# A change to a kernel

A Trainium2 kernel in Tile. Each change is traced through the code before it is run; then its result is given, and at the end why.

## The inputs

From the reference program:

~~~python
D_MODEL = 1024
BATCH = 1
SEQ = 1024
DEPTH = 1
DEC_BATCH = 8
DEC_SEQ = 8
PAST_LEN = 1024
PAGE_SIZE = 128
HEAD_DIM = 64
N_HEADS = D_MODEL // HEAD_DIM
N_KV_HEADS = 4
GQA_GROUP = N_HEADS // N_KV_HEADS
ATTN_W = N_HEADS * HEAD_DIM
KV_W = N_KV_HEADS * HEAD_DIM
WINDOW = 128
BLOCK = 128
CHUNK = 128
GMLP_CH = 128
GMLP_GROUPS = 6
GMLP_W = GMLP_GROUPS * GMLP_CH
D_FF = 2816
CONV_W = 3
EPS = 1e-5
NEG = -1e30
IN_SIZES = (ATTN_W, KV_W, KV_W, GMLP_W, GMLP_W, D_MODEL, D_MODEL)
IN_COLS = ATTN_W + 2 * KV_W + 2 * GMLP_W + 2 * D_MODEL
kernel_name = 'hybrid_swa_sink_gmlp_convffn_step'
_drawn_inputs = setup_inputs
def setup_inputs(seed: int = 0) -> dict:
    key = jax.random.key(seed)
    ks = jax.random.split(key, 24)
    f32 = jnp.float32
    def nrm(k, shape, scale):
        return jax.random.normal(k, shape, f32) * scale
    win_buf = min(WINDOW, PAST_LEN)
    return {
        'x_prompt': nrm(ks[0], (BATCH, SEQ, D_MODEL), 1.0),
        'x_sample': nrm(ks[1], (DEC_BATCH, DEC_SEQ, D_MODEL), 1.0),
        'cache_win_k': nrm(ks[2], (DEPTH, DEC_BATCH, win_buf, N_KV_HEADS, HEAD_DIM), 1.0),
        'cache_win_v': nrm(ks[3], (DEPTH, DEC_BATCH, win_buf, N_KV_HEADS, HEAD_DIM), 1.0),
        'state_conv': nrm(ks[4], (DEPTH, DEC_BATCH, CONV_W - 1, 2 * D_FF), 1.0),
        'norm_mix': 1.0 + nrm(ks[5], (DEPTH, D_MODEL), 0.02),
        'w_in': nrm(ks[6], (DEPTH, D_MODEL, IN_COLS), D_MODEL ** -0.5),
        'sinks': nrm(ks[7], (DEPTH, N_HEADS), 1.0),
        'gmlp_ln_g': 1.0 + nrm(ks[8], (DEPTH, GMLP_W), 0.02),
        'gmlp_ln_b': nrm(ks[9], (DEPTH, GMLP_W), 0.02),
        'gmlp_ws': nrm(ks[10], (DEPTH, GMLP_GROUPS, CHUNK, CHUNK), CHUNK ** -0.5),
        'gmlp_bs': 1.0 + nrm(ks[11], (DEPTH, GMLP_GROUPS, CHUNK), 0.05),
        'w_branch_attn': nrm(ks[12], (DEPTH, ATTN_W, D_MODEL), ATTN_W ** -0.5),
        'w_branch_gmlp': nrm(ks[13], (DEPTH, GMLP_W, D_MODEL), GMLP_W ** -0.5),
        'w_out': nrm(ks[14], (DEPTH, D_MODEL, D_MODEL), D_MODEL ** -0.5),
        'norm_ffn': 1.0 + nrm(ks[15], (DEPTH, D_MODEL), 0.02),
        'w_up': nrm(ks[16], (DEPTH, D_MODEL, 2 * D_FF), D_MODEL ** -0.5),
        'conv_w': nrm(ks[17], (DEPTH, CONV_W, 2 * D_FF), CONV_W ** -0.5),
        'conv_b': nrm(ks[18], (DEPTH, 2 * D_FF), 0.02),
        'w_down': nrm(ks[19], (DEPTH, D_FF, D_MODEL), D_FF ** -0.5),
        'norm_final': 1.0 + nrm(ks[20], (D_MODEL,), 0.02),
    }
def setup_inputs(seed=0):
    import zlib
    import numpy as np
    out = dict(_drawn_inputs(seed))
    spreads = {}
    factors = {'sinks': 24.316,
     'gmlp_ln_g': 24.417,
     'gmlp_ln_b': 24.312,
     'gmlp_bs': 3.139,
     'norm_ffn': 2.866,
     'conv_b': 3.838,
     'norm_final': 25.734}
    for name, (base, spread) in spreads.items():
        noise = np.random.default_rng([zlib.crc32(name.encode()), seed]).standard_normal(out[name].shape)
        drawn = base * np.exp(spread * noise) if base else spread * noise
        out[name] = __import__('jax').numpy.asarray(drawn.astype(out[name].dtype))
    for name, factor in factors.items():
        out[name] = (out[name] * factor).astype(out[name].dtype)
    return out
~~~

## The kernel

This version passes the check below. Parts that the changes do not touch are left out, as marked.

~~~python
from contextlib import ExitStack
import concourse.bass as bass
import concourse.tile as tile
from concourse import mybir
F32 = mybir.dt.float32
F32R = mybir.dt.float32r
I32 = mybir.dt.int32
AF = mybir.ActivationFunctionType
ALU = mybir.AluOpType
AX = mybir.AxisListType
PSUM = bass.MemoryType.PSUM
DRAM = bass.MemoryType.DRAM
P = 128
D = 1024
KD = 8
NS = 64
NPR = 1024
T = NS + NPR
HT = T // 2
NKV = 4
NH = 16
NG = 6
GW = 768
# ... lines 24 to 28 left out
def layer(tc, a):
    nc = tc.nc
    V, S, G, PE = nc.vector, nc.scalar, nc.gpsimd, nc.tensor
    def split(hi, lo, src, pin=False):
        for x in (S.copy(hi, src), V.tensor_sub(lo, src, hi.bitcast(F32))):
            if pin:
                tc.keep_in_program_order(x)
    def scale_split(hi, lo, src, by):
        S.activation(hi, src, AF.Copy, scale=by)
        V.scalar_tensor_tensor(lo, src, by, hi.bitcast(F32), ALU.mult, ALU.subtract)
    with ExitStack() as top:
        dram = top.enter_context(tc.tile_pool(name="dram", bufs=1, space=DRAM))
        x1d = [dram.tile([P, T], F32, name=f"x1d_{c}") for c in range(KD)]
        zd = [[dram.tile([P, 594], F32, name=f"zd_{f}_{e}") for e in range(2)] for f in range(FEW)]
        td = [dram.tile([P, 7, HT], F32, name=f"td_{i}") for i in range(NFF // 2)]
        cst = top.enter_context(tc.tile_pool(name="cst", bufs=1))
# ... lines 45 to 51 left out
        S.copy(warm, eps)
        gains = cst.tile([P, 3, KD], F32, name="c_gains")
        nc.scalar.dma_start(gains, a["gains"])
        ones = cst.tile([P, P], F32, name="c_ones")
        V.memset(ones, 1.0)
        ident = cst.tile([P, P], F32, name="c_ident")
        class Weights:
            def __init__(self, pool, raws, slots):
                self.pool, self.raws = pool, raws
                self.rings, self.n_slot, self.left = [(pool, slots)], 0, None
# ... lines 62 to 68 stand in the diff
            def add_pair(self, a_, b_, spread=False):
                if spread:
                    self.in_place.add(len(self.items))
                self.units += [(len(self.items), j) for j in (SPREAD if spread else range(7))]
                self.items.append(((a_, b_), KD, None))
            def add_own(self, load, src):
                self.units.append((len(self.items), "own"))
                self.items.append(((load,), 4, src))
            def add_pre(self, src, k):
                self.units.append((len(self.items), "pre"))
                self.items.append(((None,), k, src))
            def slot(self, pairs=False):
                rings = self.rings if pairs else self.rings[:1]
                at = self.n_slot % sum(n for _, n in rings) if pairs else 0
# ... lines 83 to 87 left out
            def half(self, pairs):
                if self.left is None or self.left[0] != pairs:
# ... lines 90 to 92 left out
                _, h, l = self.left
# ... lines 94 to 100 left out
                    t = self.pool.tile([P, KD, P], F32, name="wraw", bufs=self.raws)[:, 0:k]
                self.last = nc.sync.dma_start(t, src)
                return t
            def load(self, upto):
                while self.loaded < min(upto, len(self.items)):
                    srcs, k, _ = self.items[self.loaded]
                    ts = []
                    if srcs[0] is None:
                        srcs = ()
                    elif callable(srcs[0]):
                        ts.append(srcs[0]())
                        srcs = ()
                    for src in srcs:
                        t = self.pool.tile([P, KD, P], F32, name="wraw", bufs=self.raws)
                        self.last = nc.sync.dma_start(t[:, 0:k, :], src[:, 0:k, :])
                        ts.append(t)
                    self.raw[self.loaded] = ts
                    self.loaded += 1
            def start(self, places):
                for i, place in enumerate(places):
                    self.raw[i] = [self.pool.tile([P, KD, P], F32, name="wraw", bufs=self.raws)]
                self.loaded = self.emitted = self.used = len(places)
                self.first = places
            def load_part(self, i, lo, hi):
                self.last = nc.sync.dma_start(self.raw[i][0][:, lo:hi], self.items[i][0][0][:, lo:hi])
            def split_part(self, i, lo, hi):
                h, l = self.first[i]
                split(h[:, lo:hi], l[:, lo:hi], self.raw[i][0][:, lo:hi])
                if hi == KD:
                    self.raw.pop(i)
            def total(self, name):
                if name not in self.sums:
                    ta, tb = self.raw[self.units[self.emitted][0]]
# ... lines 134 to 136 left out
                    if name in ("s2", "s4") and self.units[self.emitted][0] in self.in_place:
                        t = x
                    else:
                        t = self.sm.tile([P, 4, P], F32, name="ws", bufs=2)
# ... lines 141 to 143 left out
            def emit(self, upto):
                while self.emitted < min(upto, len(self.units)):
                    i, j = self.units[self.emitted]
                    _, k, dest = self.items[i]
                    if j not in ("own", "pre") and dest and not dest[0]():
                        break
                    self.load(i + 1)
                    t = self.raw[i][0] if j != "pre" else None
                    if j == "pre":
                        h, l = self.slot() if k > 4 else self.half(True)
                        for e, to in enumerate((h, l)):
                            self.last = nc.sync.dma_start(to[:, 0:k].bitcast(F32), dest[:, e])
                    elif j == "own":
                        h, l = self.half(False)
                        split(h, l, dest(t))
# ... lines 159 to 164 stand in the diff
                        split(h[:, 0:k], l[:, 0:k], t[:, 0:k, :])
                    else:
                        h, l = self.half(j != "half")
                        src = t[:, 0:k, :]
                        if j != "half":
                            tb = self.raw[i][1]
                            src = (lambda: t[:, 0:4], lambda: self.total("s1"),
                                   lambda: self.total("s2"), lambda: self.total("s4"),
                                   lambda: self.total("s3"), lambda: t[:, 4:8],
                                   lambda: tb[:, 4:8])[j]()
                        split(h, l, src)
                    self.made[self.emitted] = (h, l)
                    self.emitted += 1
                    if self.emitted == len(self.units) or self.units[self.emitted][0] != i:
                        self.raw.pop(i)
                        self.sums = {}
            def get(self, ahead=1, loads=3):
# ... lines 182 to 189 left out
                return self.made.pop(u)
        def mm3(ps, chunks, w, hs, k0, k1, nk):
            wh, wl = w
            for k in range(k0, k1):
                ah, al = hs[k]
                for i, (u, v) in enumerate(((wh, ah), (wh, al), (wl, ah))):
                    for lo, c0, c1 in chunks:
                        PE.matmul(ps[:, lo:lo + c1 - c0], u[:, k, :], v[:, c0:c1],
                                  start=(k == 0 and i == 0), stop=(k == nk - 1 and i == 2))
        W = Weights(top.enter_context(tc.tile_pool(name="wp", bufs=2)), 4, 4)
        W.sm = top.enter_context(tc.tile_pool(name="sm", bufs=2))
# ... lines 201 to 203 left out
        def right(stack, name, bufs=1):
            return stack.enter_context(tc.tile_pool(name=name, bufs=bufs, side="right", reuse_waits="tile"))
        def combine(t4, b11, b12, b21, b22, eng=G):
            eng.tensor_sub(t4[:, 0], b11, b12)
            eng.tensor_sub(t4[:, 2], b22, b12)
            V.scalar_tensor_tensor(t4[:, 1], t4[:, 2], -1.0, b11, ALU.mult, ALU.subtract)
            V.scalar_tensor_tensor(t4[:, 3], t4[:, 1], -1.0, b21, ALU.mult, ALU.subtract)
        def wt(i):
            return a["wt"][i].rearrange("p (k c) -> p k c", c=P)
        class Chain:
            def __init__(self, g, tx, ps, keeps, places, spread=False):
                self.g, self.n2, self.tx = g, (288, 256)[g], tx[g]
                self.ps, self.keeps, self.places, self.spread = ps, keeps, places, spread
                self.bank, self.kept = {}, {}
            def keep(self, name, src, by=1.0):
# ... lines 219 to 221 left out
                else:
                    S.activation(t, src, AF.Copy, scale=by)
                self.kept[name] = t
            def put(self, e, half, op, x, y):
                for to, lo, hi in self.places(e, half):
                    op(to, pick(x, to, lo, hi), pick(y, to, lo, hi))
            def product(self, j, w):
# ... lines 229 to 231 left out
                first = name not in self.bank
                if first:
                    self.bank[name] = self.ps.tile([P, 512], F32, name="st")[:, :self.n2]
                ps = self.bank[name]
                wh, wl = w
                for kk in range(4):
                    th, tl = (x[:, (0, 1, 2, 6, 3, 5, 4)[j]] for x in self.tx[kk])
                    for i, (u, v) in enumerate(((wh, th), (wh, tl), (wl, th))):
                        PE.matmul(ps, u[:, kk, :], v, start=first and kk + i == 0,
                                  stop=kk == 3 and i == 2, skip_group_check=True)
# ... lines 242 to 246 left out
                elif j == 2:
                    self.keep("u", ps)
                    if self.spread:
                        G.tensor_sub(kept["n"], kept["n"], kept["u"])
                        self.put(1, 1, G.tensor_sub, kept["n"], kept["5"])
                elif j == 3:
                    self.put(0, 1, V.tensor_add, kept["u"], ps)
                elif j == 4:
                    self.keep("n", ps, -1.0)
                    if not self.spread:
                        self.put(1, 1, G.tensor_sub, kept["n"], kept["5"])
                elif j == 5:
                    self.put(0, 0, V.tensor_add, kept["1"], ps)
                elif self.spread:
                    for to, lo, hi in self.places(1, 0):
                        V.scalar_tensor_tensor(to, pick(ps, to, lo, hi), -1.0, pick(kept["u"], to, lo, hi),
                                               ALU.mult, ALU.subtract)
                else:
                    for to, lo, hi in self.places(1, 0):
                        S.activation(to, pick(ps, to, lo, hi), AF.Copy, scale=-1.0)
# ... lines 267 to 269 left out
        groups = [dict(g=0, n=576, off=0, soff=NS, base=192, mbase=448, blk0=0,
                       chunks=[(192, 0, 320), (512, 320, 576)],
                       toks=[("s", 0), *((i, NS + P * i) for i in range(4))]),
                  dict(g=1, n=512, off=576, soff=0, base=0, mbase=0, blk0=4,
                       chunks=[(0, 0, 512)], toks=[(4 + i, P * i) for i in range(4)])]
# ... lines 275 to 278 left out
        vsd = dr("vsd", [NS, 256])
        qsd = dr("qsd", [P, KD, NS])
# ... lines 281 to 283 left out
        vd = [dr(f"vd{i}", [P, NKV, P]) for i in range(7)]
        v3d = dr("v3d", [P, 256])
        dvd = [None, *(dr(f"dvd{i}", [P, NKV, P]) for i in range(1, 8))]
        gvd = {name: dr(f"gvd{name}", [P, GW]) for gr in groups for name, _ in gr["toks"]}
        vnd = [dr(f"vnd{gr['g']}", [P, NG, len(gr["toks"]), P]) for gr in groups]
        t1d = [dr(f"t1d{kk}", [P, 7, 256]) for kk in range(4)]
        sd_ = [[dr(f"sd{g}{c}", [P, n]) for c in range(NG)] for g, n in ((0, 576), (1, 512))]
        msd = [dr(f"msd{c}", [P, 576]) for c in range(KD)]
        upd = [[dr(f"upd{f}_{j}", [P, 2, 4, P]) for j in range(7)] for f in range(NPRE)]
# ... lines 293 to 298 left out
        with ExitStack() as ph1:
            c1 = ph1.enter_context(tc.tile_pool(name="c1", bufs=1))
# ... lines 301 to 305 left out
            def stage(n):
                return stg.tile([P, 576], F32, name="stg")[:, :n]
            late = {}
            def load_late():
# ... lines 310 to 316 left out
                w2 = c1.tile([NS, NG, NS], F32, name="c_wss")
                w2r = stg.tile([P, 576], F32, name="stg")[:NS, :NG * NS]
                nc.sync.dma_start(w2r, a["wss"])
                m2 = stg.tile([P, 576], F32, name="stg")[:NS, :NG * NS].bitcast(I32)
# ... lines 321 to 325 left out
            wide = {}
            def dest256(key, half):
                def ready():
                    return "pool" in wide and (key[1] == 0 or "again" in wide)
                def go():
                    if half == 0:
                        wide[key] = tuple(wide["pool"].tile([P, KD, 256], F32R, name=x, bufs=2)
                                          for x in ("w2h", "w2l"))
                    h, l = wide[key]
# ... lines 335 to 337 left out
            for key in (("gv", 0, 0), ("gv", 0, 1), ("v", 0), ("gv", 0, 2), ("gv", 1, 0), ("gv", 1, 1)):
                for i in range(2):
                    W.add(wt(V0 + i if key[0] == "v" else GV0 + 2 * key[2] + i), KD, dest256(key, i))
            for (kind, c, d), gs in seq:
                W.add_pair(wt(a_tiles[kind][0] + c), wt(a_tiles[kind][1] + d), len(gs) == 1)
            for c in range(8):
                W.add(a["wpb"][c].rearrange("p (k c) -> p k c", c=P), NG)
            for at in (PA0, PA0, WO0, WO0):
                for c in range(8):
                    W.add(wt(at + c), KD)
            order = [*range(FEW, 9), 0, *range(9, 15), 1, *range(15, NFF), 2]
            for f in range(NPRE):
                for j in SPREAD:
                    W.add_pre(upd[f][j], 4)
            early = set(range(NPRE, FEW))
            for f in [*range(NPRE, FEW), *order]:
                W.add_pair(wt(UP0 + f), wt(UP0 + NFF + f), f in early)
# ... lines 355 to 360 left out
            def dn_unit(j, i):
                wp_, wq = wt(DN0 + half_p[i]), wt(DN0 + half_q[i])
                def a22():
                    t = own_tile("a22", i)
                    W.last = nc.sync.dma_start(t, wq[:, 4:8])
                    return t
                def first(t):
                    V.tensor_add(own_tile("s3", i), t[:, 0:4], t[:, 4:8])
                    return t[:, 0:4]
                def add(to, x, y):
                    tc.keep_in_program_order(V.tensor_add(to, x, y))
                    return to
                none = lambda: None
                return {5: (lambda: W.raw_part(wq[:, 0:4]), lambda t: t),
                        0: (lambda: W.raw_part(wp_), first),
# ... lines 376 to 378 left out
                        1: (lambda: W.raw_part(wp_[:, 4:8]), lambda t: add(t, t, own["a22", i])),
                        3: (lambda: W.raw_part(wq[:, 0:4]), lambda t: add(t, t, own["s2", i]))}[j]
            for j in DN_ORDER:
                for i in range(NFF // 2):
                    W.add_own(*dn_unit(j, i))
            rstg = [c1.tile([P, len(gr["toks"])], F32, name=f"rst{gr['g']}") for gr in groups]
            lnst = c1.tile([P, 9, 3, 6], F32, name="lnst")
            pso = ExitStack()
            psa = pso.enter_context(tc.tile_pool(name="psa", bufs=7, space=PSUM))
            def bank():
                return psa.tile([P, 512], F32, name="st")
# ... lines 390 to 397 stand in the diff
                acc, n, toks = rsg[g], groups[g]["n"], groups[g]["toks"]
                for lo, hi in ((0, 320), (320, n)) if g == 0 else ((0, n),):
                    ps = bank()
                    for i, (name, at) in enumerate(toks):
                        m = NS if name == "s" else P
                        if lo <= at < hi:
                            PE.matmul(ps[:, at - lo:at - lo + m], rstg[g][0:m, i:i + 1].to_broadcast([m, P]),
                                      ident[0:m, 0:m], start=True, stop=True)
                    S.copy(acc[:, lo:hi], ps[:, 0:hi - lo])
            pa0, hs0o, th0, xro = ExitStack(), ExitStack(), ExitStack(), ExitStack()
            gvp = pa0.enter_context(tc.tile_pool(name="gvp", bufs=4))
            hp1 = pa0.enter_context(tc.tile_pool(name="hs1", bufs=1))
            wide["pool"] = pa0.enter_context(tc.tile_pool(name="wide", bufs=2))
            hp0 = right(hs0o, "hs0")
            rsg = [pool.tile([P, gr["n"]], F32, name=f"rs{gr['g']}") for gr, pool in zip(groups, (c1, hp1))]
            hs = [[], []]
            def h_of(g, k, x):
                n = groups[g]["n"]
                hh, hl = ((hp0, hp1)[g].tile([P, n], F32R, name=f"h{y}{k}") for y in "hl")
                for s in (slice(0, 320), slice(320, n)) if k == g == 0 else (slice(0, n),):
                    scale_split(hh[:, s], hl[:, s], x[:, s], gains[:, 0, k:k + 1])
                hs[g].append((hh, hl))
            def mm_tok(ps, g, lo, w, k):
                (ah, al), (wh, wl) = hs[g][k], w
# ... lines 422 to 456 stand in the diff
                if key in (("v", 1), ("gv", 1, 2)):
                    wide[key] = wide[key[0], 0, *key[2:]]
# ... lines 459 to 471 stand in the diff
            for _ in range(9):
                PE.matmul(idle[:, 0:P], ones, ones, start=True, stop=True)
            xk = [hp0.tile([P, 576], F32, name=f"x{k}") for k in range(KD)]
            places = [dest256(("gv", 0, 0), i)[1]() for i in range(2)]
            W.start([p[2:] for p in places])
            toks0 = groups[0]["toks"]
            nc.sync.dma_start(xk[0][:, 0:320], a["xt"][0:P, 0:320])
            for x, parts in enumerate((((0, 0, 2), (1, 0, 2)), (), ((0, 2, 4), (1, 2, 4)),
                                       ((0, 4, KD),), ((1, 4, KD),), (), (), ())):
                for part in parts:
                    W.load_part(*part)
                if x:
                    dma = load_x(groups[0], x, xk[x])
                else:
                    nc.sync.dma_start(xk[0][:, 320:576], a["xt"][0:P, 320:576])
            ps5 = [bank()[:, :256] for _ in toks0]
            for k, x in enumerate(xk):
                for part in ([(0, 0, 2), (1, 0, 2)], [], [(0, 2, 4), (1, 2, 4)], [],
                             [(0, 4, KD), (1, 4, KD)], [], [], [])[k]:
                    W.split_part(*part)
                h_of(0, k, x)
                for kx in () if k == 0 else (0, 1) if k == 1 else (k,):
                    for i, (_, lo) in enumerate(toks0):
                        mm_tok(ps5[i], 0, lo, wide["gv", 0, 0], kx)
# ... lines 496 to 501 stand in the diff
            with tc.issue_after(dma.ins):
                load_late()
            def first_out():
                stats_tok(0)
                for i in range(len(toks0)):
                    gv_out(0, i, 0, ps5[i])
            def x_job(k):
                def go():
                    x = stage(512)
# ... lines 511 to 519 left out
            tokens(0, ("gv", 0, 1), lambda i, ps: gv_out(0, i, 1, ps), jobs, first_out)
            tokens(0, ("v", 0), lambda i, ps: v_out(0, i, ps), jobs)
            stats_all(0)
            tokens(0, ("gv", 0, 2), lambda i, ps: gv_out(0, i, 2, ps), jobs)
# ... lines 524 to 533 left out
            def sums_of(g, kk):
                x_in(4 * g + kk + 1)
                n2, x = groups[g]["n"] // 2, xin.pop(4 * g + kk)
                for e in range(2):
                    k = kk + 4 * e
                    V.scalar_tensor_tensor(x[:, e], x[:, e], gains[:, 0, k:k + 1], rsg[g], ALU.mult, ALU.mult)
# ... lines 540 to 542 left out
            def t0_job(kk):
                def go():
                    first, t4, rest = sums_of(0, kk)
                    txa[0][kk] = th, tl = tuple(t0h.tile([P, 7, 288], F32R, name=f"t{y}{kk}") for y in "hl")
                    split(th[:, 0], tl[:, 0], first)
                    split(th[:, 1:5], tl[:, 1:5], t4)
                    split(th[:, 5:7], tl[:, 5:7], rest)
                return go
            def t1_job(kk):
                def go():
                    first, t4, rest = sums_of(1, kk)
                    nc.sync.dma_start(t1d[kk][:, 0], first)
# ... lines 555 to 561 left out
            wide["again"] = True
            W.emit(W.used + 2)
            for p3 in (2, 0, 1):
                tokens(1, ("gv", 1, p3), lambda i, ps: gv_out(1, i, p3, ps), jobs)
# ... lines 566 to 575 left out
            def t1_load(i):
                if i < len(t1_list):
                    kk, lo, hi = t1_list[i]
                    x = t1_raw[i] = stage(512).rearrange("p (h c) -> p h c", h=2)[:, :hi - lo]
                    nc.sync.dma_start(x, t1d[kk][:, lo:hi])
            def t1_split(i):
                def go():
                    kk, lo, hi = t1_list[i]
                    th, tl = (t[:, lo:hi] for t in txa[1][kk])
                    x = t1_raw.pop(i)
                    tc.keep_in_program_order(S.copy(th, x))
                    V.tensor_sub(tl, x, th.bitcast(F32))
                    t1_load(i + 3)
                return go
            t1_all = [t1_split(i) for i in range(len(t1_list))]
            jobs = [lambda: [t1_load(i) for i in range(3)], none, none] + [
                lambda i=i: [go() for go in t1_all[i:i + 2]] for i in (0, 2)] + t1_all[4:]
            lno = ExitStack()
            def ln_scale(g):
# ... lines 595 to 602 stand in the diff
            def ln_job(g, i):
                def go():
                    if "lnp" not in late:
                        lnp = late["lnp"] = poola("ln", 1, lno)
                        for x in ("lng", "lnb"):
                            late[x] = lnp.tile([P, GW], F32, name=x)
# ... lines 609 to 631 stand in the diff
                lno.close()
                mp = late["mp"] = poola("mix", 1, mxo)
                for x in ("wst", "bsb"):
                    late[x] = mp.tile([P, NG, P], F32, name=x)
                    nc.sync.dma_start(late[x], a[x])
                G.affine_select(late["wst"], late["wst"], [[0, NG], [1, P]], ALU.is_ge, 0.0, base=0,
                                channel_multiplier=-1)
            def mix_samples():
                mp = late["mp"]
                late["sm"] = mp.tile([P, NG, NS], F32, name="sm")
                ps = psa.tile([P, 512], F32, name="mx", bufs=1)
                for c in range(NG):
                    if c % 3 == 0:
                        v = stage(3 * P)[:NS].rearrange("p (c k) -> p c k", c=3)
                        nc.sync.dma_start(v, vnd[0][0:NS, c:c + 3, 0])
                    PE.matmul(ps[:, NS * c:NS * c + NS], v[:, c % 3], late["wss"][:, c, :], start=True, stop=True)
                V.tensor_add(late["sm"].rearrange("p c (b t) -> p c b t", t=8),
                             ps[:, 0:NG * NS].rearrange("p (c b t) -> p c b t", c=NG, t=8),
                             late["bsb"][:, :, None, 0:8].to_broadcast([P, NG, 8, 8]))
            mixin = {}
            def mix_load(i):
                if i < 2 * NG:
# ... lines 654 to 656 left out
                    nc.sync.dma_start(vn, vnd[g][:, c, 1 - g:5 - g])
                    gu = stage(n)
                    nc.sync.dma_start(gu, gud[c][:, gr["off"]:gr["off"] + n])
                    mixin[i] = vn, gu
            def mix_job(g, c):
                def go():
# ... lines 663 to 665 left out
                    vn, gu = mixin.pop(NG * g + c)
                    t, bsc = stage(n), late["bsb"][:, c:c + 1, :]
                    if has_s:
                        V.tensor_mul(t[:, 0:NS], late["sm"][:, c], gu[:, 0:NS])
                    ps = psa.tile([P, 512], F32, name="mx", bufs=1)
                    for i in range(4):
                        PE.matmul(ps[:, P * i:P * i + P], vn[:, i], late["wst"][:, c, :],
# ... lines 673 to 680 left out
            def a_finish(pair, g, zs):
                kind, c, d = pair
                off, n = groups[g]["off"], groups[g]["n"]
                for e, (x, z) in enumerate(zip((c, d), zs)):
                    if kind == "q":
                        S.activation(z, z, AF.Copy, scale=0.125)
# ... lines 687 to 692 left out
                        if g == 0:
                            nc.sync.dma_start(qsd[:, x], z[:, 0:NS])
                        continue
                    if kind == "k":
                        q = late["qk"].tile([P, 2, 576], F32R, name="q", bufs=2)[:, :, :n]
                        split(q[:, 0], q[:, 1], z)
                        nc.sync.dma_start(kd[x][:, :, off:off + n], q.bitcast(F32))
                        if g == 0:
                            nc.sync.dma_start(a["ksn"][:, x], z[:, 0:NS])
# ... lines 702 to 704 left out
                    if kind == "gu":
                        S.activation(z, z, AF.Gelu_apprx_tanh)
                    elif kind == "g":
                        S.activation(z, z, AF.Sigmoid)
                    to = {"gu": gud, "g": sgd[e]}[kind][x]
                    nc.sync.dma_start(to[:, off:off + n], z)
# ... lines 711 to 713 left out
            def load_s(g, c):
                if c < NG:
                    s_raw[c] = stage(groups[g]["n"])
                    nc.sync.dma_start(s_raw[c], sd_[g][c])
            def split_s(g, pool, c, pin=False):
                x = pool.tile([P, 2, groups[g]["n"]], F32R, name=f"s{g}{c}")
                split(x[:, 0], x[:, 1], s_raw.pop(c), pin)
                ss[g].append((x[:, 0], x[:, 1]))
            def prepare_samples():
# ... lines 723 to 725 left out
                def samples():
                    smp["qs"] = qs = sq.tile([P, 2, 8, 2, 4, 8], F32, name="qs")
                    smp["kn"] = sq.tile([P, 2, NS], F32, name="kn")
                    smp["vs"] = sq.tile([NS, 2 * P], F32, name="vs")
                    smp["m"] = sp.tile([P, P + 4 * NS], I32, name="msamp")
                    G.memset(qs, 0.0)
                    f = stage(KD * NS).rearrange("p (c t) -> p c t", t=NS)
                    for to, src in ((f, qsd), (smp["kn"], a["ksn"]), (smp["vs"], vsd), (smp["m"], a["msamp"])):
                        nc.sync.dma_start(to, src)
                    for c in range(KD):
                        kv = c // 2
                        r = 64 * (kv % 2)
                        for par in range(2):
                            G.tensor_copy(qs[r:r + 64, kv // 2, :, kv % 2, 2 * (c % 2) + par, :],
                                          f[64 * par:64 * par + 64, c].rearrange("p (b t) -> p b t", t=8))
                def cache(name, src, i):
                    def go():
                        t = sp.tile([P, 8, P], F32, name="cache", bufs=3)
                        nc.sync.dma_start(t, a[src][i])
                        smp[name].append(t)
# ... lines 746 to 758 left out
            def operands(gr, kv):
                def go():
                    if kv == NKV:
# ... lines 762 to 765 left out
                    at, nk = ((NS, 512), (448, 640))[g]
# ... lines 767 to 775 left out
            def prepare(gr):
# ... lines 777 to 780 left out
                gr["vst"], gr["dvst"] = {}, {}
                def value(name, src, i):
                    def go():
                        t = gr[name][i] = vp.tile([P, NKV, P], F32R, name=f"{name}{i}")
# ... lines 785 to 787 left out
                return [operands(gr, 0)] * (1 - g) + [value("vst", vd, vs[0])] + [
                    x for i in range(len(ds)) for x in (
                        [value("vst", vd, vs[i])] * (i > 0) + [value("dvst", dvd, ds[i])])] + [operands(gr, 1)]
            done, prep, qko = [], [], ExitStack()
            late["qk"] = poola("qk", 1, qko)
            for at, (pair, gs) in enumerate(seq):
# ... lines 794 to 805 left out
                for j in range(7):
                    w = W.get(3, 1 if j < 4 else 4 if at == len(seq) - 1 else 2)
                    for ch in chains:
                        ch.product(j, w)
                    if done:
                        done.pop(0)()
# ... lines 812 to 821 left out
            psp = ph1.enter_context(tc.tile_pool(name="psp", bufs=1, space=PSUM, reuse_waits="tile"))
# ... lines 823 to 827 left out
            actp.append(bo[0].enter_context(tc.tile_pool(name="act0", bufs=1, reuse_waits="tile")))
# ... lines 829 to 856 left out
                            V.tensor_mul(t, t, st["ps"][:, base:base + n])
# ... lines 858 to 883 left out
            def attention(gr, pieces):
                g, n, off, soff = gr["g"], gr["n"], gr["off"], gr["soff"]
                has_s = soff > 0
                act, kst, vst, dvst, qt = actp[g], *(gr[x] for x in ("kst", "vst", "dvst", "qt"))
# ... lines 888 to 899 left out
                if has_s:
# ... lines 901 to 935 left out
                    def tr_s(kc):
                        s2 = st[kc]
                        pt, pn = psp.tile([P, 512], F32, name="pt"), psp.tile([P, 512], F32, name="po")
# ... lines 939 to 946 left out
                    def pv_s(kc):
                        pts, vc = st[kc], smp["vc"][kc]
                        po = psp.tile([P, 512], F32, name="po")
                        PE.matmul(po, vs[:, kc * P:kc * P + P], pts[0:NS, 512:1024], start=True, stop=False,
                                  skip_group_check=True)
                        for b in range(8):
                            s = slice(64 * b, 64 * b + 64)
                            PE.matmul(po[:, s], vc[:, b, :], pts[:, s], start=False, stop=b == 7,
                                      skip_group_check=True)
                        for kv in (2 * kc, 2 * kc + 1):
                            of = sp.tile([P, 2, NS], F32, name="of", bufs=2)
# ... lines 958 to 977 left out
                with tc.tile_pool(name=f"at{g}", bufs=1) as ap:
# ... lines 979 to 1014 left out
                    def tr_p(kv, i):
                        s = st.pop((kv, i))
                        pt = psp.tile([P, 512], F32, name="pt")
# ... lines 1018 to 1041 left out
                        of = ap.tile([P, 2, P], F32, name="of", bufs=2)
# ... lines 1043 to 1229 left out
        def t_upto(loads, splits):
            for n in range(len(ts["raw"]), min(loads, 7 * (NFF // 2))):
                j, i = DN_ORDER[n // (NFF // 2)], n % (NFF // 2)
                raw = dnp["t"].tile([P, HT], F32, name="traw", bufs=4)
# ... lines 1234 to 1240 left out
        def pool2(name, bufs, **kw):
            return ph2.enter_context(tc.tile_pool(name=name, bufs=bufs, reuse_waits="tile", **kw))
# ... lines 1243 to 1247 left out
            ps, rt = psu.tile([P, 512], F32, name="st"), up.tile([P, 4], F32, name="rt", bufs=1)
# ... lines 1249 to 1254 left out
            rs = psu.tile([P, 512], F32, name="st")
# ... lines 1256 to 1259 left out
        def t1_pieces(rs_last):
# ... lines 1261 to 1266 left out
            def first(kk):
# ... lines 1268 to 1347 left out
        later, held = [], {}
# ... lines 1349 to 1374 left out
        for at, f in enumerate(order):
# ... lines 1376 to 1397 left out
        with ExitStack() as ph3:
            def pool3(name, bufs, **kw):
                return ph3.enter_context(tc.tile_pool(name=name, bufs=bufs, reuse_waits="tile", **kw))
            NU = NFF // 2
            x1, acc = {}, []
# ... lines 1403 to 1423 left out
            def square(dh, th, m, e, first=False, add=True):
                lo, hi = spans[e]
                x, to = x1[dh, th][:, m, lo:hi], acc[th][:, lo:hi]
# ... lines 1427 to 1476 left out
            psd = ph3.enter_context(tc.tile_pool(name="psd", bufs=6, space=PSUM, reuse_waits="tile"))
            psl = ph3.enter_context(tc.tile_pool(name="psl", bufs=2, space=PSUM, reuse_waits="tile"))
            bank = [psd.tile([P, 512], F32, name="dn") for _ in range(6)]
# ... lines 1480 to 1501 left out
            for at, j in enumerate(DN_ORDER):
# ... lines 1503 to 1506 left out
                for lo, hi in blocks:
                    if at == 0:
                        if lo in (2, 5):
                            later.pop(0)()
                        if lo == 8:
# ... lines 1512 to 1516 left out
                            acc += [lp.tile([P, HT], F32, name=f"acc{th}") for th in range(2)]
# ... lines 1518 to 1556 left out
def layout(np, x_prompt, x_sample, cache_win_k, cache_win_v, state_conv, norm_mix, w_in, sinks,
# ... lines 1558 to 1583 left out
    ins["lng"] = np.tile(gmlp_ln_g[0][None], (P, 1))
    ins["lnb"] = np.tile(gmlp_ln_b[0][None], (P, 1))
# ... lines 1586 to 1589 left out
    same = (u[:, None] // 8 == u[None] // 8) & (u[:, None] % 8 <= u[None] % 8)
# ... lines 1591 to 1597 left out
    st = state_conv[0].reshape(8, 2, 44, P).transpose(3, 2, 0, 1)
# ... lines 1599 to 1626 left out
~~~

## The check

Each version is built for the chip and then run in the instruction-level simulator with its race detector on. The run must end, and the outputs must be finite and agree with the reference within bounds. A version can fail by a data race, a semaphore race, a deadlock, NaN or inf, wrong values, a read of memory that it has not written, or a refusal by the build. The simulator fills memory that was never written with NaN and refuses most reads of bytes that still belong to an earlier tile. Tile gives a tile its slot at its first write; tiles of one tag take their slots in the order in which the code first writes them, while other ready work may be reordered; a deadlock over slots is found when the kernel is built. The race detector takes semaphore waits and drains, with what follows from them, as order. Queue order serves between TensorE's matmuls and transposes, except in the row-tile case below; on another engine it does not order a compute instruction's write after an earlier compute instruction's read, whatever the distance. It also counts as data races, when nothing orders them, two engines on one PSUM bank and 32-partition quadrant, reads included; two matmuls from different row tiles of one tiling mode into one bank and quadrant; and two Pool instructions in which different Q7 cores both read or both write the same 16 partitions, the cores being counted from each operand's start partition. A wait on an engine's compute instruction covers its earlier compute instructions. Most reads of SBUF or PSUM bytes last written under another tensor's name are refused, padding included.

## Change 1, to the kernel above

~~~diff
--- before.py
+++ after.py
@@ -62,7 +62,7 @@
                 self.items, self.units, self.more = [], [], None
                 self.raw, self.made, self.sums = {}, {}, {}
                 self.loaded = self.emitted = self.used = 0
-                self.sm, self.in_place = None, set()
+                self.sm, self.in_place, self.seen = None, set(), []
             def add(self, src, k, dest=None):
                 self.units.append((len(self.items), "dest" if dest else "full" if k > 4 else "half"))
                 self.items.append(((src,), k, dest))
@@ -159,6 +159,7 @@
                     elif j == "dest":
                         h, l, hd, ld = dest[1]()
                         split(hd, ld, t[:, 0:k, :])
+                        self.seen.append(t)
                     elif j == "full":
                         self.left = None
                         h, l = self.slot()
@@ -390,8 +391,9 @@
             def stats_tok(g):
                 acc = rsg[g]
                 pt = bank()[:, :len(groups[g]["toks"])]
-                for i, (_, lo) in enumerate(groups[g]["toks"]):
-                    PE.matmul(pt[:, i:i + 1], acc[:, lo:lo + P], ones[:, 0:1], start=True, stop=True)
+                for i, (name, lo) in enumerate(groups[g]["toks"]):
+                    for r, m in ((0, NS), (64, NS)) if name == "s" else ((0, P),):
+                        PE.matmul(pt[r:r + m, i:i + 1], acc[:, lo:lo + m], ones[:, 0:1], start=True, stop=True)
                 S.activation(rstg[g], pt, AF.Sqrt, bias=eps, scale=1.0 / D)
                 V.reciprocal(rstg[g], rstg[g])
             def stats_all(g):
@@ -422,35 +424,49 @@
                 for i, (u, v) in enumerate(((ah, wh), (ah, wl), (al, wh))):
                     PE.matmul(ps, u[:, lo:lo + P], v[:, k, :], start=k + i == 0,
                               stop=k == KD - 1 and i == 2)
+            hsf = hp0.tile([P, KD, NS], F32, name="hsf")
+            def samples_tile():
+                ps, raw = bank()[:, :P], [W.seen.pop(0) for _ in range(2)]
+                for k in range(KD):
+                    for e in range(2):
+                        PE.matmul(ps[64 * e:64 * e + 64], hsf[:, k], raw[e][:, k], start=k == 0, stop=k == KD - 1,
+                                  skip_group_check=True)
+                return ps
+            def s_out(key, ps):
+                v = gvp.tile([P, 256], F32, name="gv")[:, 0:P]
+                S.activation(v, ps, AF.Copy if key[0] == "v" else AF.Gelu_apprx_tanh, scale=rstg[0][:, 0:1])
+                for e in range(2):
+                    x = v[64 * e:64 * e + 64]
+                    if key[0] == "v":
+                        nc.sync.dma_start(vsd[:, P * e:P * e + P], x)
+                        nc.sync.dma_start(a["vsn"].rearrange("b t c -> (b t) c")[:, P * e:P * e + P], x)
+                    else:
+                        c = 256 * key[2] + P * e
+                        nc.sync.dma_start(gvd["s"][0:NS, c:c + P], x)
             def v_out(g, i, ps):
                 name = groups[g]["toks"][i][0]
                 v = gvp.tile([P, 256], F32, name="gv")
                 S.activation(v, ps, AF.Copy, scale=rstg[g][:, i:i + 1])
-                if name == "s":
-                    nc.sync.dma_start(vsd, v[0:NS])
-                    for b in range(8):
-                        nc.sync.dma_start(a["vsn"][b], v[8 * b:8 * b + 8])
-                else:
-                    if name == 4:
-                        late["v"] = gvp.tile([P, 256], F32, name="gv")
-                        nc.sync.dma_start(late["v"], v3d)
-                    for to, x in ((vd, v), (dvd, None)):
-                        if x is None and name:
-                            x = gvp.tile([P, 256], F32, name="gv")
-                            V.tensor_sub(x, v, late["v"])
-                        if x is not None and name < len(to):
-                            t = gvp.tile([P, NKV, P], F32R, name="vst", bufs=2)
-                            split(t[:, :, 0:64], t[:, :, 64:128], x.rearrange("p (h d) -> p h d", d=64))
-                            nc.sync.dma_start(to[name], t.bitcast(F32))
-                    late["v"] = v
-                    if name == 3:
-                        nc.sync.dma_start(v3d, v)
+                if name == 4:
+                    late["v"] = gvp.tile([P, 256], F32, name="gv")
+                    nc.sync.dma_start(late["v"], v3d)
+                for to, x in ((vd, v), (dvd, None)):
+                    if x is None and name:
+                        x = gvp.tile([P, 256], F32, name="gv")
+                        V.tensor_sub(x, v, late["v"])
+                    if x is not None and name < len(to):
+                        t = gvp.tile([P, NKV, P], F32R, name="vst", bufs=2)
+                        split(t[:, :, 0:64], t[:, :, 64:128], x.rearrange("p (h d) -> p h d", d=64))
+                        nc.sync.dma_start(to[name], t.bitcast(F32))
+                late["v"] = v
+                if name == 3:
+                    nc.sync.dma_start(v3d, v)
                 if name == 7:
                     nc.sync.dma_start(a["vp"], v)
             def gv_out(g, i, p3, ps):
                 v = gvp.tile([P, 256], F32, name="gv")
                 S.activation(v, ps, AF.Gelu_apprx_tanh, scale=rstg[g][:, i:i + 1])
-                if g == 0:
+                if g == 0 and i:
                     V.bn_stats(lnst[:, i, p3], v)
                 nc.sync.dma_start(gvd[groups[g]["toks"][i][0]][:, 256 * p3:256 * p3 + 256], v)
             def tokens(g, key, out, jobs, between=None):
@@ -459,13 +475,18 @@
                 else:
                     W.get()
                     W.get()
-                for i, (_, lo) in enumerate(groups[g]["toks"]):
-                    ps = bank()[:, :256]
-                    for k in range(KD):
-                        mm_tok(ps, g, lo, wide[key], k)
-                    if between and i == 0:
-                        between()
-                    out(i, ps)
+                for i, (name, lo) in enumerate(groups[g]["toks"]):
+                    if name == "s":
+                        first = samples_tile()
+                    else:
+                        ps = bank()[:, :256]
+                        for k in range(KD):
+                            mm_tok(ps, g, lo, wide[key], k)
+                        if between and i == 1 - g:
+                            between()
+                        if i == 1 - g == 1:
+                            s_out(key, first)
+                        out(i, ps)
                     if jobs:
                         jobs.pop(0)()
             idle = bank()
@@ -496,6 +517,7 @@
             W.load(5)
             W.emit(4)
             for k, x in enumerate(xk):
+                G.tensor_scalar(hsf[:, k], x[:, 0:NS], gains[:, 0, k:k + 1], None, ALU.mult)
                 S.activation(x, x, AF.Square)
                 if k:
                     V.tensor_add(rsg[0], xk[0] if k == 1 else rsg[0], x)
@@ -595,8 +617,11 @@
                 n = len(groups[g]["toks"])
                 mv = late["lnp"].tile([P, 5, 2], F32, name="mv", bufs=2)[:, 0:n]
                 sd, mr = (late[x][:, 5 * g:5 * g + n] for x in ("sd", "mr"))
+                if g == 0:
+                    G.memset(mv[:, 0], 1.0)
                 for t in range(n):
-                    V.bn_aggr(mv[:, t], lnst[:, 5 * g + t, 0:3 - g])
+                    m = P if g or t else NS
+                    V.bn_aggr(mv[0:m, t], lnst[0:m, 5 * g + t, 0:2 if g or t == 0 else 3])
                 S.activation(sd, mv[:, :, 1], AF.Sqrt, bias=eps)
                 V.reciprocal(sd, sd)
                 V.scalar_tensor_tensor(mr, mv[:, :, 0], -1.0, sd, ALU.mult, ALU.mult)
@@ -609,23 +634,25 @@
                             nc.sync.dma_start(late[x], a[x])
                         for x in ("sd", "mr"):
                             late[x] = lnp.tile([P, 9], F32, name=x)
+                    for t, name in ((0, "s"),) * (g == i == 0) + ((5 + i, 4 + i),) * (g == 0 and i < 4):
+                        for e in range(2):
+                            m = P if t else NS
+                            x = stage(384)[0:m]
+                            nc.sync.dma_start(x, gvd[name][0:m, 384 * e:384 * e + 384])
+                            V.bn_stats(lnst[0:m, t, e], x)
                     if i == 0:
                         ln_scale(g)
-                    if g == 0 and i < 4:
-                        for e in range(2):
-                            x = stage(384)
-                            nc.sync.dma_start(x, gvd[groups[1]["toks"][i][0]][:, 384 * e:384 * e + 384])
-                            V.bn_stats(lnst[:, 5 + i, e], x)
                     lnp, name = late["lnp"], groups[g]["toks"][i][0]
-                    v = lnp.tile([P, GW], F32, name="v", bufs=2)
-                    nc.sync.dma_start(v, gvd[name])
-                    S.activation(v, v, AF.Identity, bias=late["mr"][:, 5 * g + i:5 * g + i + 1],
-                                 scale=late["sd"][:, 5 * g + i:5 * g + i + 1])
-                    V.tensor_mul(v, v, late["lng"])
-                    V.tensor_add(v, v, late["lnb"])
-                    nc.sync.dma_start(vnd[g][:, :, i], v.rearrange("p (g c) -> p g c", c=P))
+                    m = NS if name == "s" else P
+                    v = lnp.tile([P, GW], F32, name="v", bufs=2)[0:m]
+                    nc.sync.dma_start(v, gvd[name][0:m])
+                    S.activation(v, v, AF.Identity, bias=late["mr"][0:m, 5 * g + i:5 * g + i + 1],
+                                 scale=late["sd"][0:m, 5 * g + i:5 * g + i + 1])
+                    V.tensor_mul(v, v, late["lng"][0:m])
+                    V.tensor_add(v, v, late["lnb"][0:m])
+                    nc.sync.dma_start(vnd[g][0:m, :, i], v.rearrange("p (g c) -> p g c", c=P))
                     if name == "s":
-                        nc.sync.dma_start(a["gvs"], v[0:NS])
+                        nc.sync.dma_start(a["gvs"], v)
                 return go
             lns = [ln_job(gr["g"], i) for gr in groups for i in range(len(gr["toks"]))]
             def mix_first():
~~~

### Trace

1. The diff, hunk by hunk.
 - `Weights.__init__`: a list `seen` is added.
 - `emit`, "dest" branch: each raw tile (tag `wraw`, 4 slots) goes into `seen`.
 - `stats_tok`: the "s" column of `pt` is written by two 64-row matmuls, rows 0:64 and 64:128.
 - New `hsf` [P, 8, 64] in `hs0`, plus `samples_tile` (one tile of tag `st`, pool `psa`, 7 slots) and `s_out` (tag `gv`).
 - `v_out` loses its sample arm. `gv_out` skips `bn_stats` for i = 0 of group 0.
 - `tokens`: "s" goes to `samples_tile`; `between` moves from i == 0 to i == 1 - g; `s_out` follows it.
 - `xk` loop: a Pool `tensor_scalar` fills `hsf`.
 - `ln_scale` and `ln_job`: sample statistics on 64 rows, read back from `gvd["s"]`.

2. `seen`. `W.start` sets `emitted = 2`, and items 0 and 1 are split by `split_part`, which appends nothing. `W.emit(4)` then handles units 2 and 3, the two halves of ("gv", 0, 1), and appends both raw tiles. The first `samples_tile` runs in `tokens(0, ("gv", 0, 1), ...)` and pops exactly those. The next two sample calls are ("v", 0) and ("gv", 0, 2), which follow in the same order as the `W.add` loop. The pairing is right. Group 1 has no "s" and pops nothing.

3. Do the raw tiles live long enough? A raw tile's release now waits for the sample matmuls. With 4 slots, item 6 takes item 2's slot, so its load waits for `samples_tile` on items 2 and 3. Those matmuls need only `hsf` and the loaded raws, not item 6. The body of `get` is left out, so its exact look-ahead is not counted, but this chain alone shows no cycle.

4. `stats_tok` operands. For "s", `acc[:, 0:64]` is stationary and `pt[0:64, 0:1]`, then `pt[64:128, 0:1]`, are the outputs. Both halves of column 0 are written before `S.activation(rstg[g], pt, ...)` reads all 128 rows. Start partitions 0 and 64 are legal column tiles. The two writes fall in different quadrants, so neither `start` clears the other's written bits, by the Trainium skill's page "PSUM — Partial Sum Buffer".

5. `samples_tile` operands. For each k, e: `ps[64e:64e+64]` gets `hsf[:, k]` (64 columns) against `raw[e][:, k]` (128 columns), fp32 on both sides, contraction over 128 partitions. The two accumulation groups sit in quadrants 0-1 and 2-3 of one bank, so their `start` flags do not disturb each other. `hsf[:, k]` is written from `x[:, 0:NS]` in code ahead of the in-place Square on `x`, and Tile orders that write after the read. Legal.

6. The `st` slots up to the first `tokens` call. `psa` has `bufs=7`, and every `bank()` call uses tag `st`.
 - Tile 1: `idle = bank()`, used by the warm-up matmuls.
 - Tiles 2 to 6: `ps5 = [bank()[:, :256] for _ in toks0]`; `toks0` has ("s", 0) and four prompt blocks, five in all.
 Old order in `tokens`: i = 0 took tile 7, then `between()` ran `stats_tok`, whose `pt` was tile 8 and took the slot of `idle`. That slot is free once its matmuls are done, so the count fitted exactly.

7. New order, g = 0, key ("gv", 0, 1), `between = first_out`.
 - i = 0: `first = samples_tile()` writes tile 7, the last unused slot. No reader is issued yet. One job is popped.
 - i = 1: `ps = bank()[:, :256]` is tile 8; its eight `mm_tok` calls write it, in the slot of `idle`.
 - Then `if between and i == 1 - g: between()` runs `stats_tok(0)`; `pt` is tile 9 and needs a slot.
 Which of the seven slots can be freed before `pt` is written?

8. The holders, each with the reader that would release it:
 - `ps5[0..4]`, five slots: released by `gv_out(0, i, 0, ps5[i])`, whose activation has `scale=rstg[g][:, i:i + 1]`.
 - Tile 7: released by `s_out(key, first)`, with `scale=rstg[0][:, 0:1]`.
 - Tile 8: released by `out(i, ps)`, that is `gv_out(0, 1, 1, ps)`, with a scale from `rstg[0]`.
 All seven readers need `rstg[0]`. It is written by `S.activation(rstg[g], pt, AF.Sqrt, ...)` and the reciprocal after it, so only after `pt` is filled. `pt` waits for a slot, every slot waits for a reader, and every reader waits for `pt`. The cycle is closed.

9. Could reordering save it? `pt` would have to be written before tile 7 or 8. Tiles of one tag are first written in the order in which the code writes them, so `pt` cannot pass tile 8. The other PSUM tag in the pool, `mx`, has its own slot and does not lend it. The code that defines `bank` is printed, and so is the whole path from `idle` to `stats_tok`, so no left-out line returns a slot between them; the jobs at i = 0 could only take more. The suspicion stands on every schedule.

10. The remaining places, briefly. `gvd["s"]` gets all rows for columns 0:256 from `gv_out`, and rows 0:64 for the rest from `s_out`; `ln_job` reads `gvd[name][0:m]` with m = 64, and `mix_samples` reads only `vnd[0][0:NS, ...]`. No unwritten row is read.

11. `ln_scale`: `G.memset(mv[:, 0], 1.0)` fills the rows 64:128 that `bn_aggr(mv[0:64, 0])` leaves, ahead of the 128-row Sqrt. In `lnst`, column 0 has two entries (e = 0, 1) and `0:2` is read for t = 0; t = 1..4 have three from `gv_out`. The counts agree.

12. Weighing. The arithmetic and the shapes of the sample path hold up. The move of `between` past the second `bank()` call puts eight mutually dependent live tiles on seven slots. That is certain and should be met when the kernel is built, ahead of any numeric result. The forecast is a deadlock over the `st` slots.

Verdict before the run: it deadlocks (chance of passing: 3 in 100).

### Result

The version deadlocked.

~~~text
DeadlockException: Deadlock detected!
Tile st_567 (needed by I-568, InstMatmult from kernel.py::396) is waiting for a slot of tag 'st' (without tag= or offset=, a tile's tag is its name) of pool 'psa' (bufs=7); all of that tag's slots are held by st_286, st_287, st_288, st_289, st_290, st_518, st_542.
Tile w2h_724 (needed by I-726, InstTensorCopy from kernel.py::33) is waiting for a slot of tag 'w2h' (without tag= or offset=, a tile's tag is its name) of pool 'wide' (bufs=2); all of that tag's slots are held by w2h_463, w2h_510.
Tile wraw_728 (needed by I-729, InstDMACopy from kernel.py::115) is waiting for a slot of tag 'wraw' (without tag= or offset=, a tile's tag is its name) of pool 'wp' (bufs=4); all of that tag's slots are held by wraw_461, wraw_508, wraw_514, wraw_722.
Tile x_1254 (needed by I-1255, InstDMACopy from kernel.py::277) is waiting for a slot of tag 'x' (without tag= or offset=, a tile's tag is its name) of pool 'xr' (bufs=2); all of that tag's slots are held by x_1125, x_1165.
If the tiles on a line above must be live at the same time, raise bufs= for their tag or give some of them another tag.
  line 1650, in kernel: with tile.TileContext(nc) as tc:
~~~

## Trying a fix

Steps 6 to 8 found this fault: `st_567` is `pt`, `st_286` to `st_290` are `ps5`, `st_518` is the sample tile and `st_542` the first prompt tile. `between()` has to run before `st_542` is first written, leaving `idle`'s slot to `pt`.

~~~diff
--- before.py
+++ after.py
@@ -479,9 +479,11 @@
                     if name == "s":
                         first = samples_tile()
+                        if between:
+                            between()
                     else:
                         ps = bank()[:, :256]
                         for k in range(KD):
                             mm_tok(ps, g, lo, wide[key], k)
-                        if between and i == 1 - g:
+                        if between and i == 0:
                             between()
                         if i == 1 - g == 1:
~~~

The order becomes `idle`, five of `ps5`, the sample tile, then `pt` as tile 8 in the slot of `idle`. Once `rstg[0]` exists, `gv_out` frees the `ps5` slots for the prompt tiles, and `s_out` still finds its scale. The `w2h`, `wraw` and `x` waits look like consequences. The patch adds no tile. The remaining risk is a fault that the build never reached: the longer life of raw tiles or the partial-row sample path. Chance of passing: 82 in 100.

The patched version passed the check.

The pass confirms that calling `between()` right after `samples_tile()` gives `pt` a slot; the patched version was not run on a chip. It cures the fault and keeps the sample path of the change. It gives up the change's place for `stats_tok(0)`, behind the first prompt block's matmuls. No printed call for group 1 passes `between`, so the print does not show whether the `if between and i == 0` arm in the `else` branch runs.

## Why change 1 failed

By the check's slot rule, a tag's tiles are first written in code order, and each needs a slot that is unused or released. A tile whose result lets every holder be released must therefore get its slot ahead of the last of them where they fill all of the tag's slots. Before the change, `between()` at `i == 0` protected these lines: six dependent tiles were held, and the slot of `idle` was left for `pt`.

On a chip. The build stops while the instructions are being ordered, so no program exists and nothing reaches a chip.

The trace in hindsight. The forecast was right, and steps 6 to 8 decided it.
One statement in step 9 is false: the whole path from `idle` to `stats_tok` is not printed, since lines 511 to 519, ahead of the `tokens` call, and the body of `get` are left out. Its conclusion stands, because the holder list shows that no slot was returned.
Step 3 left the body of `get` uncounted and said so. Step 9's "the jobs at i = 0 could only take more" rested on left-out lines of the jobs; the holder list shows no other tile in the tag, so nothing there was needed for the fault.
The failing version never ran the sample arithmetic of steps 4, 5, 10 and 11. The patched version ran it and passed, which also bears out step 3: the longer life of the raw tiles closed no cycle, so the `w2h`, `wraw` and `x` waits followed from the first one.

To carry over. When a change moves a tile's first write behind that of another tile of its tag, count the tag's live tiles whose readers need the moved tile's result, and check that the moved tile still finds a slot.
